# Pre-FFN residual transpose rebuilt as PSUM accumulation, residual add deferred, and a third up-projection tile issued early

A Trainium2 kernel in Tile, reviewed for correctness before it was run.

## The reference

~~~python
import math
import jax, jax.numpy as jnp
from jax import lax
import numpy as np
D_MODEL = 2048
BATCH = 1
SEQ = 256
DEPTH = 1
MIX_WIDTH = D_MODEL
ATTN_WIDTH = MIX_WIDTH // 2
SSM_WIDTH = MIX_WIDTH - ATTN_WIDTH
HEAD_DIM = 64
N_Q_HEADS = ATTN_WIDTH // HEAD_DIM
KV_RATIO = 8
N_KV_HEADS = N_Q_HEADS // KV_RATIO
KV_DIM = N_KV_HEADS * HEAD_DIM
WINDOW = 128
SSM_GROUP = 16
N_SSM_GROUPS = SSM_WIDTH // SSM_GROUP
STATE = 64
IN_COLS = ATTN_WIDTH + 2 * KV_DIM + SSM_WIDTH
D_FF = ((8 * D_MODEL // 3 + 255) // 256) * 256
CONV_WIDTH = 3
EPS = 1e-6
NEG = -1e30
kernel_name = "hybrid_swa_s5_convffn_sandwich_adaln"
def rmsnorm(x, g):
    x32 = x.astype(jnp.float32)
    y = x32 * lax.rsqrt(jnp.mean(x32 * x32, axis=-1, keepdims=True) + EPS)
    return y.astype(x.dtype) * g
def sliding_window_attention(q, k, v, sinks):
    bsz, seq = q.shape[0], q.shape[1]
    nb = seq // WINDOW
    grp = N_Q_HEADS // N_KV_HEADS
    qb = q.reshape(bsz, nb, WINDOW, N_KV_HEADS, grp, HEAD_DIM).astype(jnp.float32)
    def band(t):
        tb = t.reshape(bsz, nb, WINDOW, N_KV_HEADS, HEAD_DIM)
        prev = jnp.pad(tb, ((0, 0), (1, 0), (0, 0), (0, 0), (0, 0)))[:, :-1]
        return jnp.concatenate([prev, tb], axis=2)
    kb = band(k).astype(jnp.float32)
    vb = band(v)
    s = jnp.einsum('bnqhgd,bnkhd->bnhgqk', qb, kb) * (HEAD_DIM ** -0.5)
    qi = jnp.arange(WINDOW)[:, None]
    kj = jnp.arange(2 * WINDOW)[None, :]
    in_band = (kj > qi) & (kj <= qi + WINDOW)
    blk = jnp.arange(nb)[:, None, None]
    valid = in_band[None] & ((blk * WINDOW + kj[None] - WINDOW) >= 0)
    s = jnp.where(valid[None, :, None, None], s, NEG)
    sink = sinks.astype(jnp.float32).reshape(1, 1, N_KV_HEADS, grp, 1, 1)
    m = jnp.maximum(jnp.max(s, axis=-1, keepdims=True), sink)
    e = jnp.exp(s - m)
    p = e / (jnp.sum(e, axis=-1, keepdims=True) + jnp.exp(sink - m))
    out = jnp.einsum('bnhgqk,bnkhd->bnqhgd', p.astype(v.dtype), vb)
    return out.reshape(bsz, seq, N_Q_HEADS * HEAD_DIM)
def s5_ssm(u, lam_re, lam_im, log_step, b_re, b_im, c_re, c_im, d_skip):
    bsz, seq = u.shape[0], u.shape[1]
    dtype = u.dtype
    u4 = u.reshape(bsz, seq, N_SSM_GROUPS, SSM_GROUP).astype(jnp.float32)
    lr = lam_re.astype(jnp.float32)
    li = lam_im.astype(jnp.float32)
    dt = jnp.exp(log_step.astype(jnp.float32))[:, None]
    mag = jnp.exp(lr * dt)
    ang = li * dt
    ab_re = mag * jnp.cos(ang)
    ab_im = mag * jnp.sin(ang)
    den = lr * lr + li * li
    f_re = ((ab_re - 1.0) * lr + ab_im * li) / den
    f_im = (ab_im * lr - (ab_re - 1.0) * li) / den
    br = b_re.astype(jnp.float32)
    bi = b_im.astype(jnp.float32)
    bb_re = f_re[..., None] * br - f_im[..., None] * bi
    bb_im = f_re[..., None] * bi + f_im[..., None] * br
    bu_re = jnp.einsum('bsgh,gph->bsgp', u4, bb_re)
    bu_im = jnp.einsum('bsgh,gph->bsgp', u4, bb_im)
    a_re = jnp.broadcast_to(ab_re[None, None], (1, seq, N_SSM_GROUPS, STATE))
    a_im = jnp.broadcast_to(ab_im[None, None], (1, seq, N_SSM_GROUPS, STATE))
    def combine(e1, e2):
        a1r, a1i, b1r, b1i = e1
        a2r, a2i, b2r, b2i = e2
        return (a2r * a1r - a2i * a1i,
                a2r * a1i + a2i * a1r,
                a2r * b1r - a2i * b1i + b2r,
                a2r * b1i + a2i * b1r + b2i)
    _, _, xr, xi = lax.associative_scan(combine, (a_re, a_im, bu_re, bu_im), axis=1)
    y = (jnp.einsum('bsgp,ghp->bsgh', xr, c_re.astype(jnp.float32))
         - jnp.einsum('bsgp,ghp->bsgh', xi, c_im.astype(jnp.float32))
         + d_skip.astype(jnp.float32)[None, None] * u4)
    return y.reshape(bsz, seq, SSM_WIDTH).astype(dtype)
def causal_depthwise_conv(h, w, b):
    seq = h.shape[1]
    hp = jnp.pad(h, ((0, 0), (CONV_WIDTH - 1, 0), (0, 0)))
    out = b
    for k in range(CONV_WIDTH):
        out = out + hp[:, k:k + seq] * w[k]
    return out
def setup_inputs(seed: int = 0) -> dict:
    key = jax.random.key(seed)
    ks = jax.random.split(key, 32)
    nrm = jax.random.normal
    G, P, H = N_SSM_GROUPS, STATE, SSM_GROUP
    return {
        "x": nrm(ks[0], (BATCH, SEQ, D_MODEL), jnp.float32),
        "c": nrm(ks[1], (BATCH, D_MODEL), jnp.float32),
        "w_ada": nrm(ks[2], (DEPTH, D_MODEL, 6 * D_MODEL), jnp.float32) * (0.5 * D_MODEL ** -0.5),
        "b_ada": nrm(ks[3], (DEPTH, 6 * D_MODEL), jnp.float32) * 0.02,
        "g_pre_mix": 1.0 + 0.1 * nrm(ks[4], (DEPTH, D_MODEL), jnp.float32),
        "g_post_mix": 1.0 + 0.1 * nrm(ks[5], (DEPTH, D_MODEL), jnp.float32),
        "w_in": nrm(ks[6], (DEPTH, D_MODEL, IN_COLS), jnp.float32) * D_MODEL ** -0.5,
        "attn_sinks": nrm(ks[7], (DEPTH, N_Q_HEADS), jnp.float32),
        "lam_re": -0.5 + 0.01 * nrm(ks[8], (DEPTH, G, P), jnp.float32),
        "lam_im": jnp.pi * jnp.arange(P, dtype=jnp.float32)[None, None, :]
                  + 0.01 * nrm(ks[9], (DEPTH, G, P), jnp.float32),
        "log_step": jax.random.uniform(ks[10], (DEPTH, G), jnp.float32,
                                       minval=math.log(1e-3), maxval=math.log(1e-1)),
        "ssm_b_re": nrm(ks[11], (DEPTH, G, P, H), jnp.float32) * (2 * H) ** -0.5,
        "ssm_b_im": nrm(ks[12], (DEPTH, G, P, H), jnp.float32) * (2 * H) ** -0.5,
        "ssm_c_re": nrm(ks[13], (DEPTH, G, H, P), jnp.float32) * 0.5,
        "ssm_c_im": nrm(ks[14], (DEPTH, G, H, P), jnp.float32) * 0.5,
        "ssm_d": nrm(ks[15], (DEPTH, G, H), jnp.float32),
        "w_glu": nrm(ks[16], (DEPTH, SSM_WIDTH, SSM_WIDTH), jnp.float32) * SSM_WIDTH ** -0.5,
        "g_attn_out": 1.0 + 0.1 * nrm(ks[17], (DEPTH, ATTN_WIDTH), jnp.float32),
        "g_ssm_out": 1.0 + 0.1 * nrm(ks[18], (DEPTH, SSM_WIDTH), jnp.float32),
        "w_out": nrm(ks[19], (DEPTH, MIX_WIDTH, D_MODEL), jnp.float32) * MIX_WIDTH ** -0.5,
        "g_pre_ffn": 1.0 + 0.1 * nrm(ks[20], (DEPTH, D_MODEL), jnp.float32),
        "g_post_ffn": 1.0 + 0.1 * nrm(ks[21], (DEPTH, D_MODEL), jnp.float32),
        "w_up": nrm(ks[22], (DEPTH, D_MODEL, 2 * D_FF), jnp.float32) * D_MODEL ** -0.5,
        "conv_w": nrm(ks[23], (DEPTH, CONV_WIDTH, 2 * D_FF), jnp.float32) * CONV_WIDTH ** -0.5,
        "conv_b": nrm(ks[24], (DEPTH, 2 * D_FF), jnp.float32) * 0.01,
        "w_down": nrm(ks[25], (DEPTH, D_FF, D_MODEL), jnp.float32) * D_FF ** -0.5,
    }
def reference(x, c, w_ada, b_ada, g_pre_mix, g_post_mix, w_in, attn_sinks, lam_re, lam_im,
              log_step, ssm_b_re, ssm_b_im, ssm_c_re, ssm_c_im, ssm_d, w_glu, g_attn_out,
              g_ssm_out, w_out, g_pre_ffn, g_post_ffn, w_up, conv_w, conv_b, w_down):
    bsz, seq = x.shape[0], x.shape[1]
    c_act = jax.nn.silu(c)
    for l in range(DEPTH):
        ada = c_act @ w_ada[l] + b_ada[l]
        sh_m, sc_m, gt_m, sh_f, sc_f, gt_f = [t[:, None, :] for t in jnp.split(ada, 6, axis=-1)]
        h = rmsnorm(x, g_pre_mix[l]) * (1.0 + sc_m) + sh_m
        proj = h @ w_in[l]
        q = proj[..., :ATTN_WIDTH].reshape(bsz, seq, N_Q_HEADS, HEAD_DIM)
        k = proj[..., ATTN_WIDTH:ATTN_WIDTH + KV_DIM].reshape(bsz, seq, N_KV_HEADS, HEAD_DIM)
        v = proj[..., ATTN_WIDTH + KV_DIM:ATTN_WIDTH + 2 * KV_DIM].reshape(bsz, seq, N_KV_HEADS, HEAD_DIM)
        u = proj[..., ATTN_WIDTH + 2 * KV_DIM:]
        attn = sliding_window_attention(q, k, v, attn_sinks[l])
        y = s5_ssm(u, lam_re[l], lam_im[l], log_step[l], ssm_b_re[l], ssm_b_im[l],
                   ssm_c_re[l], ssm_c_im[l], ssm_d[l])
        z = jax.nn.gelu(y, approximate=True)
        ssm = z * jax.nn.sigmoid(z @ w_glu[l])
        merged = jnp.concatenate([rmsnorm(attn, g_attn_out[l]), rmsnorm(ssm, g_ssm_out[l])], axis=-1)
        mix = merged @ w_out[l]
        x = x + (1.0 + gt_m) * rmsnorm(mix, g_post_mix[l])
        h = rmsnorm(x, g_pre_ffn[l]) * (1.0 + sc_f) + sh_f
        up = causal_depthwise_conv(h @ w_up[l], conv_w[l], conv_b[l])
        val, gate = up[..., :D_FF], up[..., D_FF:]
        ff = (jax.nn.gelu(gate, approximate=True) * val) @ w_down[l]
        x = x + (1.0 + gt_f) * rmsnorm(ff, g_post_ffn[l])
    return x
_drawn_inputs = setup_inputs
def setup_inputs(seed=0):
    import zlib
    import numpy as np
    out = dict(_drawn_inputs(seed))
    spreads = {}
    factors = {'attn_sinks': 3.227, 'lam_re': 8.0, 'conv_b': 7.389}
    for name, (base, spread) in spreads.items():
        noise = np.random.default_rng([zlib.crc32(name.encode()), seed]).standard_normal(out[name].shape)
        drawn = base * np.exp(spread * noise) if base else spread * noise
        out[name] = __import__('jax').numpy.asarray(drawn.astype(out[name].dtype))
    for name, factor in factors.items():
        out[name] = (out[name] * factor).astype(out[name].dtype)
    return out
~~~

## The kernel before

This version passed the check below.

Parts that the change does not touch are left out, as marked.

~~~python
import math
from contextlib import ExitStack
import concourse.bass as bass
import concourse.tile as tile
from concourse import mybir
from concourse._compat import with_exitstack
F32 = mybir.dt.float32
F32R = mybir.dt.float32r
AF = mybir.ActivationFunctionType
ALU = mybir.AluOpType
AX = mybir.AxisListType
PSUM = bass.MemoryType.PSUM
DRAM = bass.MemoryType.DRAM
P = 128
D = 2048
KD = D // P
S = 256
FF = 5632
KF = FF // P
HD = 64
T = 8
NC = S // T
NQ = 32
SH = 16
EPS = 1e-6
NEG = -1e30
LATE = 11
DV = (2, 3)
MAGIC = 12582912.0
TWO_PI = 2.0 * math.pi
# ... lines 31 to 33 left out
SH_M, SC_M, GT_M, SH_F, SC_F, GT_F = range(6)
PAIRS = [((SC_M, m), (SH_M, m)) for m in range(KD)]
PAIRS += [((v, m), (v, m + 1)) for v, n in ((GT_M, KD), (SC_F, 4), (SH_F, KD)) for m in range(0, n, 2)]
PAIR = {p: n for n, p in enumerate(PAIRS)}
SINGLES = [(v, m) for v in (SC_F, GT_F) for m in range(KD) if not any((v, m) in p for p in PAIRS)]
SINGLE = {g: n for n, g in enumerate(SINGLES)}
# ... lines 40 to 50 left out
def decoder_layer(ctx: ExitStack, tc: tile.TileContext, i, out):
    nc = tc.nc
    ctx.enter_context(tc.manual_schedule(engines={mybir.EngineType.SP}))
    V, A, G, PE = nc.vector, nc.scalar, nc.gpsimd, nc.tensor
    class in_order:
# ... lines 56 to 62 left out
        def no_earlier(self, ins):
            if self.last is not None:
                tc.add_manual_dep(ins.ins, self.last.ins.name, mybir.DependencyInfo(
                    mybir.DependencyClass.NoSync, mybir.DependencyReason.DATA), reason="order")
            return ins
    const = ctx.enter_context(tc.tile_pool(name="const", bufs=1, reuse_waits="tile"))
    rawp = ctx.enter_context(tc.tile_pool(name="rawp", bufs=6, reuse_waits="tile"))
    keep = ctx.enter_context(tc.tile_pool(name="keep", bufs=1, reuse_waits="tile"))
    dram = ctx.enter_context(tc.tile_pool(name="dram", bufs=1, space=DRAM))
    psum = ctx.enter_context(tc.tile_pool(name="psum", bufs=1, space=PSUM))
    def bank(b, name):
        return psum.tile([P, 512], F32, tag=f"b{b}", name=name)
    cnt = [0]
    def raw(src, cols, name, q=None):
        cnt[0] += 1
        t = rawp.tile([P, 2048], F32, tag="raw", name=f"{name}_{cnt[0]}")
        (q or nc.sync).dma_start(t[:, :cols], src)
        return t
    c1 = const.tile([P, C1A], F32, name="c1")
# ... lines 82 to 86 left out
    def ld_x(name):
        t = keep.tile([P, 2, D], F32, tag="x", name=name)
# ... lines 89 to 92 left out
    stat = const.tile([P, 64], F32, name="stat")
    neg_half = const.tile([P, 2], F32, name="neg_half")
    V.memset(neg_half, -0.5)
    ones = const.tile([P, 32], F32, name="ones")
    V.memset(ones, 1.0)
    sel = const.tile([P, 1], F32, name="sel")
    V.reduce_sum(sel, ident[:, ::32], axis=AX.X)
    csil = const.tile([P, KD], F32, name="csil")
# ... lines 101 to 107 left out
    ada = const.tile([P, 6 * KD], F32, name="ada")
# ... lines 109 to 113 left out
    bp1 = const.tile([P, 6 * KD], F32, name="bp1")
    V.tensor_scalar_add(bp1, col("bT"), 1.0)
    shift = const.tile([P, 2, KD], F32, name="shift")
    scale = const.tile([P, 2, KD], F32, name="scale")
# ... lines 118 to 128 left out
    def rstd_of(dst, sums, width, n):
        V.tensor_scalar(dst, sums, 1.0 / n, EPS, ALU.mult, ALU.add)
        G.tensor_tensor(dst, dst, neg_half[:, :width], ALU.pow)
    def act_scale(dst, src, s_):
        A.activation(dst, src, AF.Copy, scale=s_)
    act = ctx.enter_context(tc.tile_pool(name="act", bufs=1, reuse_waits="tile"))
    s1 = ExitStack()
    s1p = ExitStack()
    p1 = s1.enter_context(tc.tile_pool(name="p1", bufs=1, reuse_waits="tile"))
    p2b = s1.enter_context(tc.tile_pool(name="p2b", bufs=1, reuse_waits="tile"))
    p2 = s1p.enter_context(tc.tile_pool(name="p2", bufs=1, reuse_waits="tile", side="right"))
    hT = [act.tile([P, 8, S], F32, tag=f"A{j}", name=f"hT{j}") for j in range(2)]
    xsq = p1.tile([P, 2, D], F32, tag="Z0", name="xsq")
    czd = p2.tile([P, 2048], F32, tag="X", name="czd")
# ... lines 143 to 145 left out
    t1 = p1.tile([P, 4096], F32, tag="Z1", name="t1")
# ... lines 147 to 175 left out
    KZ = (T - 1) * SH * T
    kdd = dram.tile([P, KZ + P * T], F32, name="kdd")
# ... lines 178 to 201 left out
    half_pi = const.tile([P, 1], F32, name="half_pi")
# ... lines 203 to 205 left out
    pwt = const.tile([P, 3, NQ, T + 1], F32, tag="pw", name="pwt")
# ... lines 207 to 240 left out
    bb = p1.tile([P, 2, NQ, SH], F32, tag="bb", name="bb")
# ... lines 242 to 250 left out
    QN = 4
# ... lines 252 to 259 left out
    W = p1.tile([P, NQ, 2, P], F32, tag="WM", name="W")
    tmp = tmp1(QN, T, SH)
    wts = {}
    def w_chunk(qc, e=G):
        qs = slice(qc * QN, (qc + 1) * QN)
        wt = wts[qc] = act.tile([P, 2, QN, T, SH], F32, tag=f"B{qc % 2}", name=f"wt{qc}")
# ... lines 266 to 278 left out
    bd = p2b.tile([P, 2, NQ, 2 * SH], F32, tag="V", name="bd")
    G.memset(bd, 0.0)
    dd = p2.tile([P, 2, 3 * P], F32, tag="s", name="dd", bufs=2)[:, 0, :P].rearrange("p (a b) -> p a b", a=T)
    G.dma_start(dd, i["d_diag"])
    mask = p2.tile([P, 2 * P], F32, name="mask")
# ... lines 284 to 288 left out
    Z = []
    def z_chunk(qc, e=G, ztmp=ztmp):
        if qc == 0:
            Z.extend(p1.tile([P, NQ, T, SH], F32, tag=f"Z{r}", name=f"Z{r}") for r in range(2))
# ... lines 293 to 297 left out
    W_AT = (2, 3, 4, 5, 6, 7, 8, 9)
    Z_AT = (10, 11, 12, 13, 14)
    Z_AT_G = (10, 11, 12)
# ... lines 301 to 319 left out
    scn = keep.tile([P, D], F32, tag="cbc", name="scn")
    a8 = [scn[:, r * 512:(r + 1) * 512].rearrange("p (q r i) -> p q r i", q=NQ, r=2) for r in range(2)]
    adap = {}
    def ada_part(n):
        ps = bank(7, "ps_ada")
        ada_mm(adaA.pop(n), ps)
        part = p2.tile([P, 3 * P], F32, tag="pT", name="part", bufs=2)[:, :2 * P]
# ... lines 327 to 340 left out
    with tc.manual_schedule(engines={mybir.EngineType.PE}):
        for k in range(-1, KD):
# ... lines 343 to 388 left out
            if n == W_AT[-1] + 1:
                for g2 in range(2):
                    A.copy(bd[g2 * HD:(g2 + 1) * HD, :, :, g2 * SH:(g2 + 1) * SH], bb[g2 * HD:(g2 + 1) * HD])
                kd = p1.tile([P, P, T], F32, tag="bb", name="kd")
# ... lines 393 to 402 left out
    def to_row(src):
        cnt[0] += 1
        row = dram.tile(list(src.shape), F32, name=f"row_{cnt[0]}")
# ... lines 406 to 410 left out
    c_row = to_row(csil)
    def split(hi, lo, src, e="av"):
        (A.copy if e[0] == "a" else V.tensor_copy)(hi, src)
        (V if e[1] == "v" else G).tensor_sub(lo, src, hi.bitcast(F32))
    def proj_held(acc, held, tt, n):
        tk = slice(tt * P, (tt + 1) * P)
        half, n2 = n // 2, n % 2
        for _, kk, nk, hi, lo, wh, wl, of in held:
            if of == half:
                for a_, b_, last in ((hi, wh, False), (hi, wl, False), (lo, wh, True)):
                    PE.matmul(acc[tt * 4 + n], lhsT=a_[:, tk], rhs=b_[:, n2 * 512:(n2 + 1) * 512],
                              start=False, stop=(kk == nk - 1 and last))
    def proj_tokens(acc, kk, nk, hi, lo, wh, wl, half, tts=(0, 1)):
        for tt in tts:
            tk = slice(tt * P, (tt + 1) * P)
# ... lines 426 to 432 left out
    V, A, G = (in_order(e) for e in free)
# ... lines 434 to 437 left out
    parts = const.tile([P, 3, 2 * P], F32, tag="pw", name="parts")
# ... lines 439 to 451 left out
    accB = []
    def mm_winb(k4, kk):
        if k4 + kk == 0:
            accB.extend(bank(b, f"accB{b}") for b in (5, 6))
# ... lines 456 to 460 left out
    uT = act.tile([P, 2, T, 4, NC], F32, tag="B0", name="uT")
    ud = dram.tile([2, T, SH, 8, 4 * NC], F32, name="ud")
    U = act.tile([P, 2, 8, 4, NC], F32, tag="B1", name="U")
# ... lines 464 to 471 left out
    kT = p2.tile([P, S], F32, name="kT")
    vT = p2.tile([P, 3 * P], F32, tag="pT", name="vT", bufs=2)[:, :S]
    A.copy(kT, accA[4][:, :S])
    A.copy(vT, accA[4][:, S:])
    qT = p2.tile([P, 8, S], F32, tag="X", name="qT")
# ... lines 477 to 483 left out
    vtok = p2.tile([P, 2, P], F32, name="vtok")
# ... lines 485 to 490 left out
    def k_half(half):
# ... lines 492 to 500 left out
        if half == 0:
            kdz.append(keep.tile([P, 2, D], F32, tag="x", name="kdz")[:, 0])
# ... lines 503 to 521 left out
    def v_turn(vb):
        if vb == 0:
            Vs.append(p2b.tile([P, NQ, 2, NC], F32, tag="V", name="Vs"))
# ... lines 525 to 529 left out
    NB, NI = 4, NC // 4
    st1, st2 = (scn[:, 1024 + r * 512:1536 + r * 512].rearrange("p (q r i) -> p q r i", q=NQ, r=2) for r in range(2))
    steps = [0]
    def scan(n):
        XB = Vs[0].rearrange("p q r (b i) -> p q r b i", b=NB)
# ... lines 535 to 551 left out
    CH = NC // 2
    def x2_half(ch):
        if ch == 0:
            X2.extend(act.tile([P, NQ // 2, 2, 2, NC], F32, tag=t, name=f"X2{t}") for t in ("A0", "B0"))
# ... lines 556 to 564 left out
    M = []
    def toeplitz():
        M.append(p1.tile([P, 8, P, 8], F32, tag="WM", name="M"))
# ... lines 568 to 570 left out
    ast = p2.tile([P, 8, 2, 6], F32, name="ast")
    pss, prob, pts = {}, {}, {}
    def att_scores(hp):
        pss[hp] = [bank(((0, 1), (5, 6))[hp > 3 and hp % 2][h2], "ps_s") for h2 in range(2)]
        for qs, ks, os_ in ((slice(0, P), slice(0, P), slice(0, P)), (slice(P, S), slice(0, S), slice(P, 3 * P))):
            for h2 in range(2):
                rows = slice(h2 * HD, (h2 + 1) * HD)
                PE.matmul(pss[hp][h2][:, os_], lhsT=qT[rows, hp, qs], rhs=kT[rows, ks], start=True, stop=True,
                          tile_position=(h2 * HD, 0), skip_group_check=True)
    def att_max(hp):
        if hp > 1 and hp % 3 == 2:
            s_ = prob[hp] = p1.tile([P, 2, 3 * P], F32, tag="bb", name="s_")
        else:
            s_ = prob[hp] = p2.tile([P, 2, 3 * P], F32, tag="s", name="s_", bufs=2)
        st = ast[:, hp]
        for h2 in range(2):
            sink = col("sinks")[:, hp + 8 * h2:hp + 8 * h2 + 1]
            for b, bs in ((0, slice(0, P)), (1, slice(P, 3 * P))):
                V.tensor_tensor_reduce(s_[:, h2, bs], pss[hp][h2][:, bs], mask[:, P - b * P:2 * P], HD ** -0.5, sink, ALU.add, ALU.max,
                                       accum_out=st[:, h2, 4 + b:5 + b])
        V.tensor_scalar_mul(st[:, :, 0:2], st[:, :, 4:6], -1.0)
        for h2 in range(2):
            for b, bs in ((0, slice(0, P)), (1, slice(P, 3 * P))):
                A.activation(s_[:, h2, bs], s_[:, h2, bs], AF.Exp, bias=st[:, h2, b:b + 1], accum_out=st[:, h2, 2 + b:3 + b])
            A.activation(st[:, h2, 4:6], st[:, h2, 0:2], AF.Exp, bias=col("sinks")[:, hp + 8 * h2:hp + 8 * h2 + 1])
    def att_norm(hp):
        st, s_ = ast[:, hp], prob[hp]
        V.tensor_add(st[:, :, 2:4], st[:, :, 2:4], st[:, :, 4:6])
        V.reciprocal(st[:, :, 2:4], st[:, :, 2:4])
        for h2 in range(2):
            for b, bs in ((0, slice(0, P)), (1, slice(P, 3 * P))):
                V.tensor_scalar_mul(s_[:, h2, bs], s_[:, h2, bs], st[:, h2, 2 + b:3 + b])
    def pv(hp, heads=(0, 1)):
        s_ = prob[hp]
        pT = pts.setdefault(hp, [])
        for h2 in heads:
            psp = bank((4, 3 if hp < 4 else 4 if hp < 6 else 6)[h2], "ps_p")
            for b in range(3):
                PE.transpose(psp[:, b * P:(b + 1) * P], s_[:, h2, b * P:(b + 1) * P], ident)
            pT.append(p2.tile([P, 3 * P], F32, tag="pT", name="pT", bufs=2))
            A.copy(pT[h2], psp[:, :3 * P])
    def att_out(hp):
        pT = pts.pop(hp)
        o = bank(7, "ps_o")
        for tk, kt, pb, first, last in ((slice(0, P), 0, 0, True, True), (slice(P, S), 0, 1, True, False),
                                        (slice(P, S), 1, 2, False, True)):
            for h2 in range(2):
                rows = slice(h2 * HD, (h2 + 1) * HD)
                PE.matmul(o[rows, tk], lhsT=vtok[:, kt, rows], rhs=pT[h2][:, pb * P:(pb + 1) * P], start=first, stop=last,
                          tile_position=(0, h2 * HD), skip_group_check=True)
        A.copy(qT[:, hp], o[:, :S])
    zys = []
    psy = {}
    def y_mu(yb, n4s=range(4)):
        if yb not in psy:
            psy[yb] = bank((2, 3)[yb % 2], "ps_y")
        for n4 in n4s:
            for g4 in range(4):
                g = 4 * (yb * 4 + n4) + g4
                PE.matmul(psy[yb][32 * g4:32 * g4 + 32, n4 * P:(n4 + 1) * P], lhsT=u_of(g), rhs=M[0][:, g % 8, :, g // 8], start=(n4 == 0),
                          stop=False, tile_position=(0, 32 * g4), skip_group_check=True)
    def y_cx(yb, n4s=range(4)):
        if yb == 0 and n4s[0] == 0:
            zys.append(p2b.tile([P, 2, T, 8, SH], F32, tag="V", name="zy"))
        ps = psy[yb]
        for n4 in n4s:
            n = yb * 4 + n4
            cs_ = slice(n4 * P, (n4 + 1) * P)
            for r in range(2):
                for q2 in range(2):
                    q = 2 * n + q2
                    PE.matmul(ps[HD * q2:HD * q2 + HD, cs_], lhsT=X2[q // 16][:, q % 16, r].rearrange("p a b -> p (a b)"),
                              rhs=Z[r][:, q].rearrange("p a b -> p (a b)"), start=False, stop=(r == 1),
                              tile_position=(0, HD * q2), skip_group_check=True)
    def y_block(yb, n4s=range(4)):
        y_mu(yb, n4s)
        y_cx(yb, n4s)
    def y_out(yb):
        ps = psy.pop(yb)
        n8 = (yb % 2) * 4
        V.tensor_copy(zys[0][:, yb // 2, :, n8:n8 + 4].rearrange("p j n h -> p n j h"),
                      ps.rearrange("p (n j h) -> p n j h", n=4, j=T))
    zTs = []
    def z_part(n):
        if n == 0:
            zTs.append(act.tile([P, 2, 4, NC, T], F32, tag="A1", name="zT"))
        zT = zTs[0]
        ps = bank(n % 2, "ps_z")
        for jj in range(4):
            PE.transpose(ps[:, jj * P:(jj + 1) * P], zys[0][:, n // 2, (n % 2) * 4 + jj].rearrange("p a b -> p (a b)"), ident)
        A.activation(zT[:, n // 2, :, :, (n % 2) * 4:(n % 2) * 4 + 4].rearrange("p a c j -> p (a c) j"),
                     ps.rearrange("p (j m) -> p m j", j=4), AF.Gelu_apprx_tanh)
    wg_ = []
    def ld_glu():
        wg_.append(raw(i["w_glu"][len(wg_)], 2048, "wglu"))
    third = []
    def att_square(m):
        if m == 0:
            third.append(p2.tile([P, 2, 3 * P], F32, tag="s", name="s_sq", bufs=2).rearrange("p a b -> p (a b)"))
        sq_sum, scr = third[0][:, :S], third[0][:, S:2 * S]
        if m == 0:
            G.tensor_mul(sq_sum, qT[:, m], qT[:, m])
        else:
            G.tensor_mul(scr, qT[:, m], qT[:, m])
            G.tensor_add(sq_sum, sq_sum, scr)
    mh = [None, None]
    ml = [None, None]
    def sum_rows(ps, sq, m=0, first=None, last=None):
        first = m == 0 if first is None else first
        last = m == 7 if last is None else last
        for tt in range(2):
            PE.matmul(ps[:, tt:tt + 1], lhsT=sq[:, tt * P:(tt + 1) * P], rhs=ones[:, :1], start=(first and tt == 0),
                      stop=last, skip_group_check=True)
    def att_highs(m0, m1):
        if m0 == 0:
            mh[0] = [pz.tile([P, S], F32R, tag=f"mh{m}", name="mh0") for m in range(8)]
        for m in range(m0, m1):
            A.activation(mh[0][m], qT[:, m], AF.Copy, scale=col("g_attn")[:, m:m + 1])
    def att_lows(m0, m1):
        if m0 == 0:
            ml[0] = act.tile([P, 8, S], F32R, tag="A0", name="ml0")
        for m in range(m0, m1):
            V.scalar_tensor_tensor(ml[0][:, m], qT[:, m], col("g_attn")[:, m:m + 1], mh[0][m].bitcast(F32), ALU.mult,
                                   ALU.subtract)
    def B(k4, *kks):
        for kk in kks:
            mm_winb(k4, kk)
    k_half(0)
    att_scores(0)
# ... lines 700 to 754 left out
    cbc.append(row_bcast(c_row, keep.tile([P, D], F32, tag="cbc", name="cbc")))
# ... lines 756 to 822 left out
    hilo = ctx.enter_context(tc.tile_pool(name="hilo", bufs=5, reuse_waits="tile"))
    hilox = s2.enter_context(tc.tile_pool(name="hilox", bufs=3, reuse_waits="tile"))
    pz = s2.enter_context(tc.tile_pool(name="pz", bufs=1, reuse_waits="tile"))
    nhl = [0]
    def hl(src, name, last=False, e="av"):
        pool = hilox if not last and nhl[0] % 8 > 4 else hilo
        nhl[0] += 1
        h = pool.tile([P, 1024], F32R, tag="hi", name=f"h_{name}")
        l = pool.tile([P, 1024], F32R, tag="lo", name=f"l_{name}")
        split(h, l, src, e)
        return h, l
    outs_, out_w = [], {}
    def ld_out():
        outs_.append(raw(i["w_out"][len(outs_)], 2048, "wout"))
    def out_hl(n):
        out_w[n // 2, n % 2] = hl(outs_[n // 2][:, (n % 2) * 1024:(n % 2 + 1) * 1024], "wout")
    ssm = act.tile([P, 8, S], F32, tag="B1", name="ssm")
    nrm = const.tile([P, 4, 2], F32, name="nrm")
    psg = {}
    def glu_mm(ct, ks=range(8)):
        if ct not in psg:
            psg[ct] = bank((0, 4, 2, 3)[ct % 4], "ps_g")
        for k in ks:
            PE.matmul(psg[ct][:, :S], lhsT=wg_[ct // 2][:, (ct % 2 * 8 + k) * P:(ct % 2 * 8 + k + 1) * P], rhs=zf[:, k],
                      start=(k == 0), stop=(k == 7))
    ld_glu()
# ... lines 849 to 857 left out
    for ct in range(8):
# ... lines 859 to 864 left out
        sg = pz.tile([P, S], F32, tag="sg", name="sg", bufs=2)
        A.activation(sg, psg.pop(ct)[:, :S], AF.Sigmoid)
        V.tensor_mul(ssm[:, ct], sg, zf[:, ct])
        if ct in (0, 1, 3, 4):
            do()
        sqs[ct] = pz.tile([P, S], F32, tag="sq0" if ct == 0 else "sq", name="sqs", bufs=1 if ct == 0 else 2)
# ... lines 871 to 875 left out
        if ct == 4:
            psq_a = bank(1, "psq_a")
            sum_rows(psq_a, third[0][:, :S], 0, True, True)
            s1p.close()
            V.tensor_scalar(nrm[:, 0], psq_a[:, :2], 1.0 / 1024, EPS, ALU.mult, ALU.add)
            V.reciprocal(nrm[:, 1], nrm[:, 0])
            V.tensor_scalar_mul(nrm[:, 2], nrm[:, 0], EPS)
        A.activation(sqs[ct], ssm[:, ct], AF.Square)
        if 0 < ct < 7:
            G.tensor_add(sqs[0], sqs[0], sqs[ct])
        for n in ((0,), (1, 2), (3,))[ct - 5] if ct > 4 else ():
            out_hl(n)
    p3 = s2.enter_context(tc.tile_pool(name="p3", bufs=1, reuse_waits="tile"))
    TAIL = 3
    acc = [bank(b, f"mix{b}") for b in range(6)]
    held = []
    def out_proj(k, half):
        wh, wl = out_w.pop((k, half))
        args = (acc, k, KD, mh[k // 8][k % 8], ml[k // 8][:, k % 8], wh, wl, half)
        if k < KD - TAIL:
            proj_tokens(*args)
        else:
            held.append(args)
    out_proj(0, 0)
    out_hl(4)
    sum_rows(psq, sqs[0], 0, True, False)
    sum_rows(psq, sqs[7], 7)
    V.tensor_scalar(nrm[:, 3], psq[:, :2], 1.0 / 1024, EPS, ALU.mult, ALU.add)
    V.tensor_mul(nrm[:, 3], nrm[:, 3], nrm[:, 1])
    G.tensor_tensor(nrm[:, 3], nrm[:, 3], neg_half, ALU.pow)
    out_proj(1, 0)
    out_hl(5)
    diags = []
    for tt in range(2):
        diags.append(p3.tile([P, P], F32, tag="diag", name="diag", bufs=2))
        V.tensor_scalar_mul(diags[tt], ident, nrm[:, 3, tt:tt + 1])
    out_proj(2, 0)
    ps = bank(6, "r_ssm")
    for tt in range(2):
        PE.matmul(ps[:, tt * P:(tt + 1) * P], lhsT=ones[:, :1].to_broadcast([P, P]), rhs=diags[tt], start=True, stop=True)
    r_ssm = p3.tile([P, S], F32, name="r_ssm")
    A.copy(r_ssm, ps[:, :S])
    acc.extend(bank(b, f"mix{b}") for b in (6, 7))
    for k in range(3):
        out_proj(k, 1)
        out_hl(6 + k)
    mh[1] = []
    ml[1] = p3.tile([P, 8, S], F32R, tag="zh", name="ml1")
    def ssm_half(m):
        for mm in (m, m + 1):
            V.scalar_tensor_tensor(ssm[:, mm], ssm[:, mm], col("g_ssm")[:, mm:mm + 1], r_ssm, ALU.mult, ALU.mult)
            mh[1].append(pz.tile([P, S], F32R, tag=f"mh{mm}", name="mh1"))
            split(mh[1][mm], ml[1][:, mm], ssm[:, mm])
    G1 = None
    nw = 9
    for k in range(3, KD):
# ... lines 932 to 944 left out
        if k == 5:
            x1 = ld_x("x1")
        if G1 is None:
            g1c = p3.tile([P, KD], F32, name="g1c")
# ... lines 949 to 951 left out
        elif G1 is not None and len(G1) == 0 and k > 6:
            G1 = [dram.tile([P, KD], F32, name="g1_row")]
            nc.sync.dma_start(G1[0], g1c)
        elif G1 is not None and len(G1) == 1:
            G1.append(p3.tile([P, D], F32, name="G1"))
# ... lines 957 to 959 left out
    while ada_in:
        do()
    V.tensor_add(scale[:, 1], ada[:, SC_F * KD:(SC_F + 1) * KD], bp1[:, SC_F * KD:(SC_F + 1) * KD])
    V.tensor_mul(scale[:, 1], scale[:, 1], col("g_pre_ffn"))
    def hl_up(f, vg, e="av"):
        wu = raw(i["w_up"][f, vg], 2048, "wup")
        return [hl(wu[:, half * 1024:(half + 1) * 1024], "wup", True, e) for half in range(2)]
    ups = [hl_up(0, 0)]
    def square_bank(pool, tt, n, acc, o):
        junk = pool.tile([P, 512], F32, tag="junk", name="junk", bufs=1)
        A.activation(junk, acc[tt * 4 + n], AF.Square, accum_out=stat[:, o + n:o + n + 1])
    def gain_bank(tt, n, acc, Gr, prod):
        V.tensor_mul(prod[:, n * 512:(n + 1) * 512], acc[tt * 4 + n], Gr[:, n * 512:(n + 1) * 512])
    def rstd_start(o, eps):
        V.reduce_sum(stat[:, o + 4:o + 5], stat[:, o:o + 3], axis=AX.X)
        V.tensor_scalar(stat[:, o + 4:o + 5], stat[:, o + 4:o + 5], 1.0 / D, eps, ALU.mult, ALU.add)
    def rstd_end(o):
        V.tensor_scalar(stat[:, o + 5:o + 6], stat[:, o + 3:o + 4], 1.0 / D, stat[:, o + 4:o + 5], ALU.mult, ALU.add)
        G.tensor_tensor(stat[:, o + 5:o + 6], stat[:, o + 5:o + 6], neg_half[:, :1], ALU.pow)
    def add_bank(tt, n, prod, dst, o):
        sl = slice(n * 512, (n + 1) * 512)
        V.scalar_tensor_tensor(dst[:, tt, sl], prod[:, sl], stat[:, o + 5:o + 6], x1[:, tt, sl], ALU.mult, ALU.add)
    def finish_rows(pool, tt, acc, Gr, dst, o, eps, store):
        cnt[0] += 1
        prod = rawp.tile([P, D], F32, tag="raw", name=f"prod_{cnt[0]}")
        for n in range(4):
            square_bank(pool, tt, n, acc, o)
            if n == 3:
                rstd_start(o, eps)
                rstd_end(o)
            gain_bank(tt, n, acc, Gr, prod)
        for n in range(4):
            if n < DV[tt]:
                add_bank(tt, n, prod, dst, o)
            else:
                sl = slice(n * 512, (n + 1) * 512)
                A.activation(prod[:, sl], prod[:, sl], AF.Copy, scale=stat[:, o + 5:o + 6])
                G.tensor_add(dst[:, tt, sl], prod[:, sl], x1[:, tt, sl])
            nc.sync.dma_start(store[tt * P:(tt + 1) * P, n * 512:(n + 1) * 512], dst[:, tt, n * 512:(n + 1) * 512])
    h2 = [act.tile([P, 4, 2, S], F32R, tag=t, name=f"h2{t}") for t in ("A1", "A0", "B0", "B1")]
    def h2_of(m):
        return h2[m // 4][:, m % 4, 0], h2[m // 4][:, m % 4, 1]
    prods = [rawp.tile([P, D], F32, tag="raw", name=f"prod{tt}") for tt in range(2)]
    psx = {}
    def x_turn(tt, n):
        psx[tt, n] = bank(tt * 4 + n, "ps_x2")
        for kk in range(4):
            k = n * 4 + kk
            PE.transpose(psx[tt, n][:, kk * P:(kk + 1) * P], x1[:, tt, k * P:(k + 1) * P], ident)
    def x_scale(tt, n):
        V.tensor_mul(prods[tt][:, n * 512:(n + 1) * 512].rearrange("p (a b) -> p a b", a=4),
                     psx[tt, n].rearrange("p (a b) -> p a b", a=4),
                     scale[:, 1, n * 4:n * 4 + 4].unsqueeze(2).to_broadcast([P, 4, P]))
    def x_split(tt, n, e):
        tk = slice(tt * P, (tt + 1) * P)
        split(h2[n][:, :, 0, tk], h2[n][:, :, 1, tk],
              prods[tt][:, n * 512:(n + 1) * 512].rearrange("p (a b) -> p a b", a=4), e)
    def up_mm(f, vg, parts):
        ps = bank((2 * f + vg) % 6, "ps_u")
        for half in range(2):
            wh, wl = parts[half]
            for k in range(8):
                kk, ks = half * 8 + k, slice(k * P, (k + 1) * P)
                PE.matmul(ps, lhsT=wh[:, ks], rhs=h2[kk // 4][:, kk % 4].rearrange("p a b -> p (a b)"), start=(kk == 0),
                          stop=(kk == KD - 1), skip_group_check=True)
                PE.matmul(ps[:, :S], lhsT=wl[:, ks], rhs=h2_of(kk)[0], start=False, stop=(kk == KD - 1), skip_group_check=True)
        return ps
    def sq(tt, n):
        square_bank(p3, tt, n, acc, 8 + 16 * tt)
    def gain(tt, n):
        gain_bank(tt, n, acc, G1, prods[tt])
    def x_add(tt, n):
        add_bank(tt, n, prods[tt], x1, 8 + 16 * tt)
        x_turn(tt, n)
    for n in range(4):
        proj_held(acc, held, 0, n)
        sq(0, n)
        if n == 2:
            rstd_start(8, nrm[:, 2, 0:1])
        if n < 3:
            gain(0, n)
    rstd_end(8)
    gain(0, 3)
    for n in range(3):
        proj_held(acc, held, 1, n)
    x_add(0, 0)
    sq(1, 0)
    gain(1, 0)
    x_add(0, 1)
    sq(1, 1)
    gain(1, 1)
    proj_held(acc, held, 1, 3)
    x_scale(0, 0)
    x_split(0, 0, "ag")
    x_add(0, 2)
    x_scale(0, 1)
    sq(1, 2)
    x_split(0, 1, "ag")
    x_add(0, 3)
    rstd_start(24, nrm[:, 2, 1:2])
    gain(1, 2)
    sq(1, 3)
    x_scale(0, 2)
    rstd_end(24)
    gain(1, 3)
    x_scale(0, 3)
    x_split(0, 2, "ag")
    x_split(0, 3, "ag")
    x_add(1, 0)
    x_add(1, 1)
    x_scale(1, 0)
    x_split(1, 0, "ag")
    x_add(1, 2)
    x_scale(1, 1)
    x_split(1, 1, "ag")
    x_add(1, 3)
    x_scale(1, 2)
    x_scale(1, 3)
    x_split(1, 2, "av")
    x_split(1, 3, "av")
    early = [up_mm(0, 0, ups.pop(0))]
    ups.extend((hl_up(0, 1, "ag"), hl_up(1, 0)))
    for tt in range(2):
        for n in range(4):
            junk = p3.tile([P, 512], F32, tag="junk", name="junk", bufs=1)
            A.activation(junk, x1[:, tt, n * 512:(n + 1) * 512], AF.Square, accum_out=stat[:, 16 + 16 * tt + n:17 + 16 * tt + n])
        rstd_start(16 + 16 * tt, EPS)
        rstd_end(16 + 16 * tt)
    early.append(up_mm(0, 1, ups.pop(0)))
    ps = bank(6, "ps_rn")
    for tt in range(2):
        diag = p3.tile([P, P], F32, tag="diag", name="diag", bufs=2)
        V.tensor_scalar_mul(diag, ident, stat[:, 21 + 16 * tt:22 + 16 * tt])
        PE.matmul(ps[:, tt * P:(tt + 1) * P], lhsT=ones[:, :1].to_broadcast([P, P]), rhs=diag, start=True, stop=True)
    s2.close()
    p4 = ctx.enter_context(tc.tile_pool(name="p4", bufs=1, reuse_waits="tile"))
    rbc = p4.tile([P, S], F32, name="rbc")
    A.copy(rbc, ps[:, :S])
    s1m.close()
    V, A, G = free
    ffa = p4.tile([P, KF, S], F32, name="ffa")
    cw = p4.tile([P, 2, KF, 4], F32, name="cw")
    G.dma_start(cw, i["conv"])
    csum = p4.tile([P, 2, LATE, 3], F32, name="csum")
    rlate = p4.tile([P, 2, LATE], F32, name="rlate")
    blate = p4.tile([P, 2, LATE, 3], F32, name="blate")
    V.tensor_copy(csum[:, :, :, 0], cw[:, :, :LATE, 2])
    V.tensor_add(csum[:, :, :, 1], csum[:, :, :, 0], cw[:, :, :LATE, 1])
    V.tensor_add(csum[:, :, :, 2], csum[:, :, :, 1], cw[:, :, :LATE, 0])
    def up_tile(f, vg, y):
        n_ = 2 * f + vg + 2
        if 2 < n_ < 2 * KF:
            ups.append(hl_up(n_ // 2, n_ % 2))
        ps = up_mm(f, vg, ups.pop(0)) if f else early[vg]
        u = p4.tile([P, S], F32, tag=f"y{vg}", name="u", bufs=3)
        A.copy(u, ps[:, S:])
        V.tensor_add(u, u, ps[:, :S])
        if f < LATE:
            V.tensor_mul(u, u, rbc)
        w_ = cw[:, vg, f]
        A.activation(y, u[:, :S], AF.Identity, scale=w_[:, 2:3], bias=w_[:, 3:4])
        V.scalar_tensor_tensor(y[:, 1:], u[:, :S - 1], w_[:, 1:2], y[:, 1:], ALU.mult, ALU.add)
        V.scalar_tensor_tensor(y[:, 2:], u[:, :S - 2], w_[:, 0:1], y[:, 2:], ALU.mult, ALU.add)
    def norm_h2(m):
        t = ffa[:, LATE + m]
        h, l = h2_of(m)
        V.tensor_add(t, h.bitcast(F32), l.bitcast(F32))
        V.tensor_mul(t, t, rbc)
    def shift_pair(m):
        ps = bank(7, "ps_ada")
        ada_mm(ld_pair((SH_F, m), (SH_F, m + 1)), ps)
        part = parts[:, m // 2 % 3]
        A.copy(part, ps[:, :2 * P])
        return part, ps[:, 2 * P:2 * P + 2], m
    def shift_cols(part, res, m):
        ada_cols(part, 2, res)
        o = SH_F * KD + m
        V.tensor_add(shift[:, 1, m:m + 2], res, col("bT")[:, o:o + 2])
    def add_shift():
        for m in range(KD):
            h, l = h2_of(m)
            t, s_ = ffa[:, LATE + m], shift[:, 1, m:m + 1]
            A.activation(h, t, AF.Identity, bias=s_)
            V.scalar_tensor_tensor(l, t, s_, h.bitcast(F32), ALU.add, ALU.subtract)
    def late_sum(n):
        f, vg = LATE - 1 - n // 2, n % 2
        t = raw(i["w_up_t"][f, vg], 2048, "wupt")
        V.tensor_tensor_reduce(t, t, shbc[0], 1.0, 0.0, ALU.mult, ALU.add, accum_out=rlate[:, vg, f:f + 1])
        V.tensor_scalar_mul(blate[:, vg, f], csum[:, vg, f], rlate[:, vg, f:f + 1])
        y = ffa[:, KF - 1 - f if vg else f]
        V.tensor_add(y[:, :2], y[:, :2], blate[:, vg, f, :2])
        A.activation(y[:, 2:], y[:, 2:], AF.Identity, bias=blate[:, vg, f, 2:3])
        if vg:
            A.activation(y, y, AF.Gelu_apprx_tanh)
            V.tensor_mul(ffa[:, f], y, ffa[:, f])
    shbc = []
    for f in range(KF):
        if f == LATE:
            add_shift()
        for vg in range(2):
            n = 2 * f + vg
            if f < LATE:
                up_tile(f, vg, ffa[:, KF - 1 - f if vg else f])
            else:
                y = p4.tile([P, S], F32, tag=f"y{vg}", name=f"y{vg}", bufs=3)
                up_tile(f, vg, y)
                if vg == 0:
                    yv = y
            if n < 2 * LATE:
# ... lines 1169 to 1172 left out
                elif n < KD:
                    shift_cols(*shp)
                    if n == KD - 1:
                        ps = bank(6, "ps_row")
                        PE.matmul(ps[:KD, :P], lhsT=shift[:, 1], rhs=ident, start=True, stop=True)
                        shr = p4.tile([KD, P], F32, name="shr")
                        A.copy(shr, ps[:KD, :P])
                        shbc.append(row_bcast(to_row(shr), keep.tile([P, D], F32, tag="cbc", name="shbc")))
            elif f < KF - LATE:
                for j in range((n - 2 * LATE) * 2 * LATE // (2 * KF - 4 * LATE),
                               (n + 1 - 2 * LATE) * 2 * LATE // (2 * KF - 4 * LATE)):
                    late_sum(j)
        if f >= LATE:
            A.activation(y, y, AF.Gelu_apprx_tanh)
            V.tensor_mul(ffa[:, f], y, yv)
    g2c = p4.tile([P, KD], F32, name="g2c")
    acc = [bank(b, f"dn{b}") for b in range(8)]
    held = []
    for f in range(KF):
        wd = raw(i["w_down"][f], 2048, "wdn")
        if f == 4:
            cbc2 = row_bcast(c_row, act.tile([P, D], F32, tag="A1", name="cbc2"))
        if f > 4 and f % 2 and f // 2 - 2 < KD:
            ada_granule(GT_F, f // 2 - 2, cbc2)
        if f == 2 * KD + 4:
            V.tensor_add(g2c, ada[:, GT_F * KD:], bp1[:, GT_F * KD:])
            V.tensor_mul(g2c, g2c, col("g_post_ffn"))
            G2 = row_bcast(to_row(g2c), act.tile([P, D], F32, tag="A0", name="G2"))
        fh = p4.tile([P, S], F32R, tag="y0", name="fh", bufs=3)
        fl = p4.tile([P, S], F32R, tag="y1", name="fl", bufs=3)
        split(fh, fl, ffa[:, f])
        for half in range(2):
            wh, wl = hl(wd[:, half * 1024:(half + 1) * 1024], "wdn", True)
            args = (acc, f, KF, fh, fl, wh, wl, half)
            if f < KF - 2:
                proj_tokens(*args)
            else:
                held.append(args)
    for tt in range(2):
        for n in range(4):
            proj_held(acc, held, tt, n)
    for tt in range(2):
        finish_rows(p4, tt, acc, G2, x1, 48 + 8 * tt, EPS, out)
def _layout(x, c, w_ada, b_ada, g_pre_mix, g_post_mix, w_in, attn_sinks, lam_re, lam_im, log_step, ssm_b_re, ssm_b_im,
            ssm_c_re, ssm_c_im, ssm_d, w_glu, g_attn_out, g_ssm_out, w_out, g_pre_ffn, g_post_ffn, w_up, conv_w, conv_b,
# ... lines 1218 to 1232 left out
    parts = {
        "cT": c[0].reshape(P, KD), "ident": np.eye(P, dtype=f32),
        "bT": np.concatenate([(rows if v in (GT_M, GT_F) else cols)(b_ada[0][v * D:(v + 1) * D]) for v in range(6)], axis=1),
        "g_pre_mix": cols(g_pre_mix[0]),
        "g_pre_ffn": cols(g_pre_ffn[0]), "g_post_mix": rows(g_post_mix[0]), "g_post_ffn": rows(g_post_ffn[0]), "g_attn": cols(g_attn_out[0][pair]),
# ... lines 1238 to 1243 left out
    def granule(v, m):
        w = w_ada[0][:, v * D:(v + 1) * D]
        return w[:, m::KD] if v in (GT_M, GT_F) else w[:, m * P:(m + 1) * P]
    a["w_adap"] = np.array([np.concatenate([granule(*g).reshape(P, KD, P) for g in p], axis=2).reshape(P, 2, D).transpose(1, 0, 2)
                            for p in PAIRS])
# ... lines 1249 to 1267 left out
    a["w_out"] = w_out[0][rows].reshape(KD, P, D)
    a["w_up"] = w_up[0].reshape(KD, P, 2, KF, P).transpose(3, 2, 1, 0, 4).reshape(KF, 2, P, 2048)
    cv = np.concatenate([conv_w[0], conv_b], axis=0)
    a["w_up_t"] = w_up[0].reshape(D, 2, KF, P)[:, :, :LATE].transpose(2, 1, 3, 0)
    a["conv"] = cv.reshape(4, 2, KF, P).transpose(3, 1, 2, 0)
    a["w_down"] = w_down[0].reshape(KF, P, D)
    return {k: np.ascontiguousarray(v) for k, v in a.items()}
def kernel(**inputs):
    import concourse.bacc as bacc
    import numpy as np
    from concourse.bass_utils import run_bass_kernel_spmd
    nc = bacc.Bacc("TRN2", target_bir_lowering=False, num_devices=1)
    arrays, args = {}, {}
    for name, a in _layout(**{k: np.asarray(v) for k, v in inputs.items()}).items():
        arrays[f"in_{name}_dram"] = a
        args[name] = nc.dram_tensor(f"in_{name}_dram", a.shape, mybir.dt.from_np(a.dtype), kind="ExternalInput").ap()
    out = nc.dram_tensor("out_0_dram", (S, D), F32, kind="ExternalOutput").ap()
    with tile.TileContext(nc, schedule_with_timeline_sim=True) as tc:
        decoder_layer(tc, args, out)
    r = run_bass_kernel_spmd(nc, [arrays], core_ids=[0])
    return r.results[0]["out_0_dram"].reshape(1, S, D)
~~~

## The change

The change shortens the path from the mixer output to the first up-projection matmuls. Instead of forming the new residual on VectorE and then transposing it, TensorE accumulates the transposed old residual (against `ident`) and the transposed gained mixer output (against a diagonal of the row rstd) in one PSUM bank. ScalarE and VectorE then scale and split that bank straight into the hi/lo halves of `h2`. The row-major residual update of `x1` moves behind the first up-projection tile, and one more up tile is computed before the pool switch.

~~~diff
--- before.py
+++ after.py
@@ -1000,21 +1000,31 @@
     def h2_of(m):
         return h2[m // 4][:, m % 4, 0], h2[m // 4][:, m % 4, 1]
     prods = [rawp.tile([P, D], F32, tag="raw", name=f"prod{tt}") for tt in range(2)]
     psx = {}
-    def x_turn(tt, n):
+    def x_old(tt, n):
         psx[tt, n] = bank(tt * 4 + n, "ps_x2")
         for kk in range(4):
             k = n * 4 + kk
-            PE.transpose(psx[tt, n][:, kk * P:(kk + 1) * P], x1[:, tt, k * P:(k + 1) * P], ident)
-    def x_scale(tt, n):
-        V.tensor_mul(prods[tt][:, n * 512:(n + 1) * 512].rearrange("p (a b) -> p a b", a=4),
-                     psx[tt, n].rearrange("p (a b) -> p a b", a=4),
-                     scale[:, 1, n * 4:n * 4 + 4].unsqueeze(2).to_broadcast([P, 4, P]))
-    def x_split(tt, n, e):
+            PE.matmul(psx[tt, n][:, kk * P:(kk + 1) * P], lhsT=x1[:, tt, k * P:(k + 1) * P], rhs=ident, start=(kk == 0),
+                      stop=False, skip_group_check=True)
+    rdiag = {}
+    def x_diag(tt):
+        o = 8 + 16 * tt
+        rdiag[tt] = p3.tile([P, P], F32, tag="diag", name="rdiag", bufs=2)
+        V.tensor_scalar_mul(rdiag[tt], ident, stat[:, o + 5:o + 6])
+    def x_new(tt, n):
+        for kk in range(4):
+            k = n * 4 + kk
+            PE.matmul(psx[tt, n][:, kk * P:(kk + 1) * P], lhsT=prods[tt][:, k * P:(k + 1) * P], rhs=rdiag[tt], start=False,
+                      stop=True, skip_group_check=True)
+    def x_split(tt, n):
         tk = slice(tt * P, (tt + 1) * P)
-        split(h2[n][:, :, 0, tk], h2[n][:, :, 1, tk],
-              prods[tt][:, n * 512:(n + 1) * 512].rearrange("p (a b) -> p a b", a=4), e)
+        for kk in range(4):
+            src, s_ = psx[tt, n][:, kk * P:(kk + 1) * P], scale[:, 1, n * 4 + kk:n * 4 + kk + 1]
+            h, l = h2[n][:, kk, 0, tk], h2[n][:, kk, 1, tk]
+            A.activation(h, src, AF.Copy, scale=s_)
+            V.scalar_tensor_tensor(l, src, s_, h.bitcast(F32), ALU.mult, ALU.subtract)
     def up_mm(f, vg, parts):
         ps = bank((2 * f + vg) % 6, "ps_u")
         for half in range(2):
             wh, wl = parts[half]
@@ -1029,9 +1039,8 @@
     def gain(tt, n):
         gain_bank(tt, n, acc, G1, prods[tt])
     def x_add(tt, n):
         add_bank(tt, n, prods[tt], x1, 8 + 16 * tt)
-        x_turn(tt, n)
     for n in range(4):
         proj_held(acc, held, 0, n)
         sq(0, n)
         if n == 2:
@@ -1039,54 +1048,62 @@
         if n < 3:
             gain(0, n)
     rstd_end(8)
     gain(0, 3)
-    for n in range(3):
-        proj_held(acc, held, 1, n)
-    x_add(0, 0)
+    x_diag(0)
+    proj_held(acc, held, 1, 0)
     sq(1, 0)
     gain(1, 0)
-    x_add(0, 1)
+    x_old(0, 0)
+    x_old(0, 1)
+    proj_held(acc, held, 1, 1)
+    x_new(0, 0)
+    x_new(0, 1)
     sq(1, 1)
     gain(1, 1)
+    x_split(0, 0)
+    x_split(0, 1)
+    x_old(0, 2)
+    x_old(0, 3)
+    x_new(0, 2)
+    x_new(0, 3)
+    proj_held(acc, held, 1, 2)
+    x_split(0, 2)
+    sq(1, 2)
+    gain(1, 2)
+    rstd_start(24, nrm[:, 2, 1:2])
+    x_split(0, 3)
+    x_old(1, 0)
+    x_old(1, 1)
     proj_held(acc, held, 1, 3)
-    x_scale(0, 0)
-    x_split(0, 0, "ag")
-    x_add(0, 2)
-    x_scale(0, 1)
-    sq(1, 2)
-    x_split(0, 1, "ag")
-    x_add(0, 3)
-    rstd_start(24, nrm[:, 2, 1:2])
-    gain(1, 2)
+    x_old(1, 2)
     sq(1, 3)
-    x_scale(0, 2)
     rstd_end(24)
+    x_diag(1)
     gain(1, 3)
-    x_scale(0, 3)
-    x_split(0, 2, "ag")
-    x_split(0, 3, "ag")
-    x_add(1, 0)
-    x_add(1, 1)
-    x_scale(1, 0)
-    x_split(1, 0, "ag")
-    x_add(1, 2)
-    x_scale(1, 1)
-    x_split(1, 1, "ag")
-    x_add(1, 3)
-    x_scale(1, 2)
-    x_scale(1, 3)
-    x_split(1, 2, "av")
-    x_split(1, 3, "av")
+    x_new(1, 0)
+    x_new(1, 1)
+    x_new(1, 2)
+    x_old(1, 3)
+    x_new(1, 3)
+    for n in range(4):
+        x_split(1, n)
     early = [up_mm(0, 0, ups.pop(0))]
-    ups.extend((hl_up(0, 1, "ag"), hl_up(1, 0)))
+    ups.append(hl_up(0, 1))
+    for n in range(4):
+        x_add(0, n)
+    ups.append(hl_up(1, 0))
+    for n in range(4):
+        x_add(1, n)
     for tt in range(2):
         for n in range(4):
             junk = p3.tile([P, 512], F32, tag="junk", name="junk", bufs=1)
             A.activation(junk, x1[:, tt, n * 512:(n + 1) * 512], AF.Square, accum_out=stat[:, 16 + 16 * tt + n:17 + 16 * tt + n])
         rstd_start(16 + 16 * tt, EPS)
         rstd_end(16 + 16 * tt)
     early.append(up_mm(0, 1, ups.pop(0)))
+    ups.append(hl_up(1, 1))
+    early.append(up_mm(1, 0, ups.pop(0)))
     ps = bank(6, "ps_rn")
     for tt in range(2):
         diag = p3.tile([P, P], F32, tag="diag", name="diag", bufs=2)
         V.tensor_scalar_mul(diag, ident, stat[:, 21 + 16 * tt:22 + 16 * tt])
@@ -1107,11 +1124,11 @@
     V.tensor_add(csum[:, :, :, 1], csum[:, :, :, 0], cw[:, :, :LATE, 1])
     V.tensor_add(csum[:, :, :, 2], csum[:, :, :, 1], cw[:, :, :LATE, 0])
     def up_tile(f, vg, y):
         n_ = 2 * f + vg + 2
-        if 2 < n_ < 2 * KF:
+        if 3 < n_ < 2 * KF:
             ups.append(hl_up(n_ // 2, n_ % 2))
-        ps = up_mm(f, vg, ups.pop(0)) if f else early[vg]
+        ps = early.pop(0) if early else up_mm(f, vg, ups.pop(0))
         u = p4.tile([P, S], F32, tag=f"y{vg}", name="u", bufs=3)
         A.copy(u, ps[:, S:])
         V.tensor_add(u, u, ps[:, :S])
         if f < LATE:
~~~

## The check

The check is the build for the chip, then a run in the instruction-level simulator with its race detector on. The run must end, and the outputs must be finite and agree with the reference within bounds. The ways it can end:

A. it passes
B. a data race: two accesses to the same memory (SBUF, PSUM or DRAM) that nothing orders, a PSUM bank conflict among them
C. a semaphore race: a wait that different increments can meet, or an increment or clear that is not ordered with a wait and can change what the wait sees
D. deadlock or hang: instructions wait on each other for ever, whether the build finds the cycle, the simulator stops, or the run times out
E. NaN or inf turns up in an output or on the way
F. wrong values: finite, but they differ from the reference by more than the check allows
G. a read of memory that was never written or still holds another tile's data, or an access out of bounds
H. the build refuses the kernel: no space, an operand or instruction that the hardware rules do not allow, or a check of the builder such as low-precision accumulation
I. the chip stops the program with an error

## The review, before the run

**PSUM accumulation in `psx` (least trusted).** `x_old` writes four 128-column slices of one bank with `start=(kk == 0)`. Slice 0 clears the bank's written-bits. Slices 1 to 3 find clear bits and overwrite. `x_new` then adds with `start=False`. This agrees with the Trainium skill's PSUM page, where a first matmul clears the whole bank over the written quadrants. The order of kk=0 before kk=1..3 matters. All eight matmuls hit one tile in one bank on one engine, and same-bank accesses within a tensor are serialized. The passing kernel already relies on this pattern in `sum_rows` and `y_mu`.

**Algebra.** `lhsT=x1[:, tt, cols]` with `rhs=ident` gives x1ᵀ. `lhsT=prods[tt][:, cols]` with `rhs=rdiag[tt]` gives prodᵀ with each token column times its rstd. The sum equals what `add_bank` plus the transpose produced. All operands are F32, and 128 columns per matmul fits.

**Bank turnover.** `psx[tt,n]` takes bank `tt*4+n` from `acc[tt*4+n]`.
- Banks 0–3 have finished `sq` and `gain` before any `x_old(0,n)`.
- `x_old(1,0)` and `x_old(1,1)` follow `gain(1,1)`.
- `x_old(1,2)` follows `gain(1,2)`.
- `x_old(1,3)` follows `sq(1,3)` and `gain(1,3)`.

No new tile waits on a reader issued later, so in-order V and A form no cycle. Up tiles take banks 0, 1 and 2, and `ps_rn` takes bank 6. Each waits only for an `x_split` that precedes it.

**ScalarE and VectorE on one bank.** In `x_split`, ACT may read slice kk+1 while DVE reads slice kk. Tile serializes same-bank pairs. `square_bank` and `gain_bank` already read one `acc` bank from these two engines. The `scalar_tensor_tensor` has a single PSUM tensor input.

**x1 and prods.** Every `x_old(tt,n)` read precedes the `x_add(tt,n)` write, and Tile tracks that hazard. The second-norm squares read `x1` after both `x_add` loops. `x_new` reads only chunks that `gain` has written.

**raw slots (6).** `wup00`, `prod0`, `prod1`, `wup01`, `wup10` and `wup11` fill exactly six. `wup20` can reuse a released one. The `w_out` tiles were already consumed by `out_hl`.

**hilo slots (5).** The held `w_out` halves n=26, 27, 28 sit in `hilo`, as do 32 and 33 for `hl_up(0,0)`. Halves 34, 35 and 36 wait for the last `proj_held`. 37 and 38 wait for `up_mm(0,0)`, and 39 waits for the first half of `up_mm(0,1)`. All of these are issued earlier. At `up_tile(1,1)`, half 43 waits for `up_mm(1,1)`, emitted just after. The old code had the same shape one tile earlier, and V and A are free there.

**Tile bookkeeping.** `early` holds (0,0), (0,1), (1,0), and `ups` is left with (1,1). With `3 < n_`, trip (1,0) appends (2,0) and pops `early`. Trip (1,1) appends (2,1) and pops (1,1). Nothing is skipped or used twice. Tile (1,0) has f < LATE, so it still gets `rbc`, and its matmul precedes `add_shift`.

**diag slots (2).** `rdiag[0]`, `rdiag[1]` and then the two later `diag` tiles reuse slots whose readers are all issued before them. No extra space is needed.

**stat columns.** Columns 8–13, 16–21, 24–29 and 32–37 do not overlap. `x_diag` follows `rstd_end` in each case, and `rstd_start(24)` sums only n=0..2, which are done.

**h2 coverage and dtypes.** Four kk, both hi and lo, and both token halves are written before `up_mm`. F32R writes by ACT Copy with a pointer scale and by `scalar_tensor_tensor` repeat `att_highs` and `att_lows`. `l` is taken against the rounded `h`, so the split loses nothing more than before.

**Numerics.** The fp32 identity matmul replaces a transpose. The extra error is of fp32 size, and other fp32 matmuls already pass.

Chances: A 89%, B 2%, C 1%, D 3%, E 0.5%, F 2%, G 1%, H 1%, I 0.5%.
Forecast: A

## The result

The version passed the check. It also gave the right result on a Trainium2 chip.

## Why

The version passed and was right on a chip. No failing variant was run, so the slips below are reasoned from the code and marked not run.

**Two products in one bank.** `x_old` writes four 128-column slices with `start=(kk == 0)`, and `x_new` adds to the same slices with `start=False`. All of them are TensorE writes to one tile, `psx[tt, n]`. Each slice's `x_old` precedes its `x_new` in code order, also for `x_old(1, 3)` and `x_new(1, 3)`. The Trainium skill's page on PSUM says that a starting matmul clears the bits of the whole 2 KiB bank, and that a later write adds only where the bit is set. So the kk=0 write clears, kk=1 to 3 overwrite cleared columns and set their bits, and `x_new` adds in all four slices.
- Slip (not run): `start=True` in every trip would clear the earlier slices' bits. `x_new` would then replace the transposed old residual in slices 0 to 2, giving finite wrong values.

**The residual is read before it is overwritten.** `x_old` reads `x1[:, tt, k * P:(k + 1) * P]`, and `add_bank` later writes `dst[:, tt, sl]` with `dst` equal to `x1`. Every `x_old` is above the `x_add` loops, so the write waits for the read.
- Slip (not run): an `x_add(0, 0)` left at its old place, before `x_old(0, 0)`, would count the mixer output twice.

**The row scale.** `x_diag(0)` follows `rstd_end(8)`, and `x_diag(1)` follows `rstd_end(24)`. `rstd_start(24, ...)` sums columns 24 to 26, and `sq(1, 2)` stands above it. Column 27 is added in `rstd_end(24)`, after `sq(1, 3)`. Scaling on the right by the diagonal multiplies each token's column, which is what `add_bank` did per row.

**Bank reuse.** `psx[tt, n]` takes bank `tt*4+n` from `acc[tt * 4 + n]`. Its last readers, `sq(tt, n)` and `gain(tt, n)`, stand above `x_old(tt, n)` every time. The closest case is bank 7: `gain(1, 3)` comes three `x_new` calls before `x_old(1, 3)`. Up tiles (0,0), (0,1) and (1,0) take banks 0, 1 and 2, after `x_split(0, 0)` to `x_split(0, 2)`.
- Slip (not run): an `x_old` and its `x_split` placed above the `gain` that frees their bank would close a cycle. VectorE, which is in order, would stand at the split, TensorE would wait for the bank, and the bank would wait for the later `gain` on VectorE.

**Queue of weights.** When the f loop starts, `early` holds (0,0), (0,1) and (1,0), and `ups` holds (1,1). With `if 3 < n_ < 2 * KF`, trips (0,0) and (0,1) append nothing, since `n_` is 2 and 3. Trip (1,0) appends (2,0) and takes the last early bank. Trip (1,1) appends (2,1) and pops (1,1).
- Slip (not run): with the old `2 < n_`, trip (0,1) would append (1,1) a second time, and trip (2,0) would multiply by the weights of (1,1).

**Slots.** `rdiag` shares the two `diag` slots, and each former holder's readers are issued first. `hl_up(1, 1)` stands after `up_mm(0, 1, ...)`, so the `hilo` slots it needs belong to matmuls already issued.

The evidence does not give the size of the numerical error, nor how near any wait comes to a cycle.

## On a chip

A simulator pass does not show how bank accesses fall in time on silicon: by the Trainium skill's page on PSUM, two engines on one bank and quadrant at once raise an error and can return wrong data. `x_split` lets ScalarE and VectorE read one bank, so it rests on the waits that Tile inserts. Here the chip run gave the right result, which supports those waits for this kernel, but no count of runs is shown.

## The review in hindsight

The forecast was right. The deciding step was "Slice 0 clears the bank's written-bits. Slices 1 to 3 find clear bits and overwrite. `x_new` then adds with `start=False`", together with the list of readers that free each bank before its `x_old`. The count of `early` and `ups` closed a place where an off-by-one would have used weights twice.

One step is imprecise. "Halves 34, 35 and 36 wait for the last `proj_held`" is too strong: `proj_held` picks weights with `half = n // 2`. If the halves are numbered in call order, as the review takes them, 26 and 28 are half 0 and last read in `proj_held(acc, held, 1, 1)`. Only 27 lasts until `proj_held(acc, held, 1, 3)`. Both calls stand above `hl_up(0, 1)`, so the conclusion does not change.

The dtype line compared `x_split` with `att_highs` and `att_lows`, which read SBUF. The new source is PSUM, which the review covered elsewhere, through its remarks on same-bank reads and on a single PSUM tensor input.

## What to carry to other kernels

When a transpose and an add are folded into one PSUM accumulation and several slices of a bank are open at once, check that only the first matmul in that bank and quadrant starts the group and that every slice gets its first write before its adding write. When an in-place update is moved later, list every reader of the old value and of the new one and check which side of the update each stands on. When one more tile is issued ahead of a loop, recount the queue, the append condition and the pool slots trip by trip.
